# A change to a kernel

A Trainium2 kernel in raw Bass. Each change is traced through the code before it is run; then its result is given, and at the end why.

## The inputs

From the reference program:

~~~python
D_MODEL = 1024
BATCH = 1
SEQ = 512
DEPTH = 1
N_HEADS = 16
HEAD_DIM = 64
N_KV = 4
GROUP = N_HEADS // N_KV
ROPE_DIM = HEAD_DIM // 4
ROPE_THETA = 500000.0
CMP_BLOCK = 32
CMP_STRIDE = 16
CMP_HIDDEN = 4 * HEAD_DIM
SEL_BLOCK = 64
SEL_TOPK = 16
WINDOW = 512
Q_BLOCK = 128
CONV_DIM = D_MODEL
CONV_WIDTH = 31
D_FF = ((8 * D_MODEL // 3 + 255) // 256) * 256
EPS = 1e-6
SPLIT_SIZES = [N_HEADS * HEAD_DIM] + [N_KV * HEAD_DIM] * 6 + [3 * N_HEADS, CONV_DIM, CONV_DIM, D_MODEL, D_MODEL]
IN_COLS = sum(SPLIT_SIZES)
_first_inputs = first_inputs
_narrow_inputs = first_inputs
POOL_WINDOWS = (2, 4, 8, 16)
N_POOL_GROUPS = 4
POOL_WIDTH = D_MODEL // 2
POOL_GROUP = POOL_WIDTH // N_POOL_GROUPS
POOL_OUT_GROUP = D_MODEL // N_POOL_GROUPS
DN_HEADS = 8
DN_HEAD_DIM = 128
DN_WIDTH = DN_HEADS * DN_HEAD_DIM
CONV_K = 4
CHUNK = 64
D_FF_2 = 4 * D_MODEL
PLE_DIM = 256
LN_EPS = 1e-5
RMS_EPS = 1e-6
L2_EPS = 1e-6
DEEPNORM_ALPHA = (2.0 * DEPTH) ** 0.25
QKV_WIDTH = 3 * DN_WIDTH
def setup_inputs(seed=0):
    out = dict(first_inputs(seed))
    for name, value in second_inputs(seed + 1).items():
        if name != "x":
            out[name + "_2"] = value
    for name, value in third_inputs(seed + 2).items():
        if name != "x":
            out[name + "_3"] = value
    return out
def setup_inputs(seed=0):
    import zlib
    import numpy as np
    out = dict(_drawn_inputs(seed))
    spreads = {}
    factors = {'g_mix_3': 2.69, 'g_pe_3': 19.821, 'sinks_3': 4.763, 'rel_bias_3': 4.497}
    for name, (base, spread) in spreads.items():
        noise = np.random.default_rng([zlib.crc32(name.encode()), seed]).standard_normal(out[name].shape)
        drawn = base * np.exp(spread * noise) if base else spread * noise
        out[name] = __import__('jax').numpy.asarray(drawn.astype(out[name].dtype))
    for name, factor in factors.items():
        out[name] = (out[name] * factor).astype(out[name].dtype)
    return out
~~~

## The kernel

This version passes the check below. Parts that the changes do not touch are left out, as marked.

~~~python
import math
from contextlib import ExitStack
import numpy as np
import concourse.bass as bass
from concourse import mybir
F32 = mybir.dt.float32
F32R = mybir.dt.float32r
I32 = mybir.dt.int32
ALU = mybir.AluOpType
ACT = mybir.ActivationFunctionType
AX = mybir.AxisListType
P = 128
S = 512
D = 1024
KT = D // P
TT = S // P
# ... lines 17 to 30 stand in the diff
       + [(f"{n}_{q}_2", 8) for q in range(4) for n in ("up", "down")] + [("ple_2", 8)],
    3: [("qk_3", 12), ("kb_3", 1), ("v_3", 5), ("gate_a_3", 8), ("gate_b_3", 8), ("up_3", 8), ("w_o_3", 8)]
       + [(f"{n}_{q}_3", 8) for q in range(4) for n in ("up", "down")] + [("ple_3", 10)],
}
def plan(blocks):
    first, count, n = {}, {}, 0
# ... lines 37 to 85 left out
    first = (m % 2 == 1) & (k == m - 1)
# ... lines 87 to 99 left out
def build(nc, t, out, blocks=(1, 2, 3)):
    ctx = ExitStack()
    FIRST, COUNT, LAST, n_units = plan(blocks)
    with ctx:
# ... lines 104 to 107 left out
        psum = ctx.enter_context(nc.psum_tensor("bank", [P, 8 * 512], F32))
        bank = [psum[:, 512 * i:512 * i + 512] for i in range(8)]
        raw = sb("raw", [P, 2, 1024])
        w_hi = sb("w_hi", [P, 2, KT, P], F32R)
        w_lo = sb("w_lo", [P, 2, KT, P], F32R)
        X = sb("X", [P, KT, S])
        with nc.sbuf_tensor("act_f", [P, 4 * KT * S], F32) as act_f:
# ... lines 115 to 118 left out
        MASKS = 3 * P + TT * NC2 + 2 * NKV * NC2
        with nc.sbuf_tensor("big_r", [P, BIG], F32R) as big_r:
            pass
        big = sb("big", [P, BIG])
        cols = sb("cols", [P, N_COLS])
        cst = sb("cst", [P, N_CONSTS])
        tmp = sb("tmp", [P, 4, S])
        stat = sb("stat", [P, 2, S])
        edge = sb("edge", [P, 24])
        HI, LO = (act[:, 0, 0], act[:, 1, 0]), (act[:, 0, 1], act[:, 1, 1])
        EMB = big_r[:, 2 * P:2 * P + 4 * S].rearrange("p (x c t) -> p x c t", x=2, t=S)
        HI, LO = HI + (EMB[:, 0],), LO + (EMB[:, 1],)
        A, B, E = 0, 1, 2
        def col(block, name, i=0, n=1):
            return cols[:, bass.ds(COLS[block][0][name] + i, n)]
        def const(block, name, n=1, i=0):
            at = CONSTS[block][0][name] + i
            return cst[:, at:at + n]
        def edge_col(name, k):
            return edge[:, bass.ds(COLS[2][0][name] + k, 1)]
        ident, ones = const(1, "ident", 128), const(1, "ones", 128)
        IDENT_R, CAUSAL_R, CAUSAL_2R = big_r[:, 0:P], big_r[:, P:2 * P], big_r[:, P:3 * P]
        CMP_MASK_R = big_r[:, 3 * P:3 * P + TT * NC2]
        KC_R = big_r[:, 3 * P + TT * NC2:MASKS].rearrange("p (x g n) -> p x g n", x=2, g=NKV)
# ... lines 143 to 145 left out
        def score_tile(n):
            kw = (n % 4 + 1) * P
# ... lines 148 to 159 left out
        Z = region(KT * ZW).rearrange("p (c t) -> p c t", t=ZW)
        Z_OUT = Z[:, :, TAPS - 1:]
        QUERIES = big_r[:, at[0]:at[0] + 16 * S].rearrange("p (h t) -> p h t", t=S)
        QK = region(16 * S).rearrange("p (c t) -> p c t", t=S)
# ... lines 164 to 172 left out
        SCR = region(4 * S)
        COS, SIN = SCR[:, 0:S], SCR[:, S:2 * S]
# ... lines 175 to 179 left out
        VC_T = region(NKV * DH)
        O_TOK = region(2 * S).rearrange("p (b q n) -> p b q n", b=2, q=TT)
        CW2K = region(2 * P).rearrange("p (c d) -> p c d", c=2)
        CW2V = region(2 * DH).rearrange("p (c d) -> p c d", c=2)
        CST = region(4)
        CMP_FACTOR = region(8).rearrange("p (b q) -> p b q", b=2)
        MX = region(4).rearrange("p (b k) -> p b k", b=2)
# ... lines 187 to 192 stand in the diff
        QKV_T = QKV[:, :, PAD:]
        OUT2 = QKV_T[:, 16:24]
        Z_GATE, GATE_B2 = QKV_T[:, 0:8], QKV_T[:, 8:16]
# ... lines 196 to 198 left out
        U_POOL = region(4 * (S + 16)).rearrange("p (c t) -> p c t", t=S + 16)
# ... lines 200 to 240 left out
        w_loaded = [sem("w_loaded_even"), sem("w_loaded_odd")]
        w_hi_ready, w_lo_ready = sem("w_hi_ready"), sem("w_lo_ready")
        mm_done = sem("mm_done")
        act_read, dve_read = sem("act_read"), sem("dve_read")
# ... lines 245 to 249 left out
        pad_cleared, conv_tap, conv_done = sem("pad_cleared"), sem("conv_tap"), sem("conv_done")
        rope_table, swapped, roped = sem("rope_table"), sem("swapped"), sem("roped")
        pair_keys_in, x_back, out_stored = sem("pair_keys_in"), sem("x_back"), sem("out_stored")
        blocks_made, hidden_ready, cmp_sum, cmp_ready = (
            sem("blocks_made"), sem("hidden_ready"), sem("cmp_sum"), sem("cmp_ready"))
        qk_done, neg_ready, exp_done, tr_done, pt_act, pv_done, merged = (
            sem(n) for n in ("qk_done", "neg_ready", "exp_done", "tr_done", "pt_act", "pv_done", "merged"))
        pads_zero, combined, o_turned, gates_open, attn_gated = (
            sem(n) for n in ("pads_zero", "combined", "o_turned", "gates_open", "attn_gated"))
        raw_kept, q_hi_made, q_lo_made, k_hi_made, k_lo_made, kc_hi_made = (
# ... lines 260 to 271 left out
        rope_sin, o_read = sem("rope_sin"), sem("o_read")
        early_in, pivot_ready, pivot_made, shifted, eps_ready, eps_added = (
            sem(n) for n in ("early_in", "pivot_ready", "pivot_made", "shifted", "eps_ready", "eps_added"))
# ... lines 275 to 277 left out
        tok_tr, tok_kept = sem("tok_tr"), sem("tok_kept")
# ... lines 279 to 296 left out
            def add(self, k, n=1):
                self[k] = self[k] + n
                return self[k]
# ... lines 300 to 312 left out
        def _(pool):
            if 1 in blocks:
                pool.memset(Z[:, :, 0:TAPS - 1], 0.0).then_inc(pad_cleared, 1)
            def low_half(U, u):
                pool.wait_ge(w_hi_ready, U + 1)
                pool.tensor_tensor(w_lo[:, u], raw[:, u].rearrange("p (k n) -> p k n", k=KT),
                                   w_hi[:, u].bitcast(F32), ALU.subtract).then_inc(w_lo_ready, 1)
            def low_halves(a, b):
                with pool.Fori(a // 2, b // 2) as i:
                    for u in range(2):
                        low_half(2 * i + u, u)
            def decay_arguments(h):
# ... lines 325 to 332 left out
                pool.tensor_tensor(d, d, GC[:, :, h:h + 1].to_broadcast([P, TT, P]), ALU.subtract).then_inc(rb_step, 1)
                pool.wait_ge(rb_step, 3 * h + 1)
                pool.tensor_tensor(d, d, const(2, "mask", 128).unsqueeze(1).to_broadcast([P, TT, P]), ALU.add).then_inc(rb_step, 1)
# ... lines 336 to 339 left out
                                   ALU.add).then_inc(rb_masked, 1)
            if 2 not in blocks:
                low_halves(0, n_units)
# ... lines 343 to 349 stand in the diff
                decay_arguments(1)
                for h in range(1, 9):
                    if h < 8:
                        pool.wait_ge(qg_ready, h + 1)
                    low_half(heads + 2 * h, 0)
                    if h + 1 < 8:
                        decay_arguments(h + 1)
                    low_half(heads + 2 * h + 1, 1)
# ... lines 358 to 360 left out
                for n, zeros in enumerate((VP[:, 0::2, :, DH:P], VP[:, 1::2, :, 0:DH], VW[:, 0::2, :, DH:P], VW[:, 1::2, :, 0:DH])):
                    low_half(early + n, n % 2)
                    pool.memset(zeros, 0.0).then_inc(pads_zero, 1)
                low_halves(early + 4, late)
                pool.wait_ge(mm_done, FIRST["ple_2"] + 6)
                pool.wait_ge(w_lo_ready, late)
                for n, (rows, parity, tiles) in enumerate(((slice(DH, P), 0, slice(0, 4)), (slice(DH, P), 0, slice(5, 8, 2)),
                                                           (slice(0, DH), 1, slice(0, 4)), (slice(0, DH), 1, slice(5, 8, 2)))):
                    pool.memset(KEYS3[rows, parity, tiles], 0.0).then_inc(pads_zero, 1)
                    pool.wait_ge(pads_zero, 3 + 5 + n)
                low_halves(late, n_units)
        @block.scalar
        def _(a):
            c = Count()
            def link(ins):
                ins.then_inc(act_step, 1)
                a.wait_ge(act_step, c.add("step"))
# ... lines 378 to 383 left out
                    a.dma_start(cols[:], t["cols"][b - 1]).then_inc(params_in, 16)
            def split_hi(U, u):
# ... lines 386 to 391 stand in the diff
            def tables(name):
                a.preload_act_table_set(name)
            LOG_EXP, SIGMOID, SILU = "natural_log_exp_and_others", "sigmoid_and_others", "silu_and_others"
            def rstd(to=1, dst=None):
                a.wait_ge(var_ready, c.add("var"))
                link(a.activation(stat[:, 0], stat[:, 0], ACT.Ln))
                a.activation(stat[:, to] if dst is None else dst, stat[:, 0], ACT.Exp, scale=-0.5).then_inc(rstd_ready, 1)
            def shifted_rstd():
                a.wait_ge(mean_ready, 1 + c.add("shifted_mean"))
                a.activation(stat[:, 0], bank[6][:], ACT.Square, scale=1.0 / D).then_inc(delta_squared, 1)
# ... lines 402 to 405 left out
            def norm_out(gain, bias, dst, extra=None, between=lambda k: None):
                base = c["x_normed"]
                for k in range(KT):
                    a.wait_ge(x_scaled, base + k + 1)
                    if extra is None:
                        a.activation(HI[dst][:, k], X[:, k], ACT.Identity, bias=bias(k), scale=gain(k)).then_inc(hi_made, 1)
                    a.activation(X[:, k], X[:, k], ACT.Identity, bias=bias(k), scale=gain(k)).then_inc(x_normed, 1)
                    if extra is not None:
                        a.wait_ge(x_normed, base + k + 1)
# ... lines 415 to 430 left out
            def loop(name, epilogue=None, begun=False):
                first, n = FIRST[name], COUNT[name]
                def two(i, begun=False):
                    for u in range(2):
                        s = (first + u) % 2
                        if u or not begun:
                            split_hi(first + 2 * i + u + 1, 1 - s)
                        if epilogue:
                            epilogue(i, u, first + 2 * i + u, s)
# ... lines 440 to 443 left out
            def stage_with_operand(name, block, gain, dst, to=1):
                base, next_unit = c["dve_read"], FIRST[name] + KT + 1
# ... lines 446 to 458 left out
            def stage_with_shifted_sums(name):
                base = c["dve_read"]
                tables(LOG_EXP)
                for k in range(KT + 1):
                    if k < KT:
                        split_hi(FIRST[name] + k + 1, (FIRST[name] + k + 1) % 2)
                    if k:
                        j = k - 1
                        a.wait_ge(dve_read, base + j + 1)
                        if j:
                            a.wait_ge(eps_added, j)
                        a.activation(tmp[:, 0], X[:, j], ACT.Square, scale=math.sqrt(1e-5)).then_inc(eps_ready, 1)
                        a.wait_ge(shifted, j + 1)
                        if j >= 2:
                            a.wait_ge(sq_added, (KT - 1) * (c["sq"] // KT) + j - 1)
                        a.activation(tmp[:, 1], SHIFTED_1[:, j], ACT.Square).then_inc(sq_ready, 1)
# ... lines 475 to 486 stand in the diff
                        if k >= 2:
                            a.wait_ge(tok_tr, base + k - 1)
                        a.activation(stat[:, k % 2], bank[U % 2][:], func(k)).then_inc(act_read, 1)
                    if k >= 1:
                        a.wait_ge(tok_tr, base + k)
                        for to, which in dst(k - 1):
                            ins = a.copy(to, bank[6 + (k - 1) % 2].rearrange("p (q n) -> p q n", q=TT)[:, :, which])
                        ins.then_inc(tok_kept, 1)
                c.add("read", n if copied else 0)
                c.add("tok", n)
# ... lines 497 to 504 left out
            def scaled_gate(func):
                base = c["gate_scaled"]
                def epilogue(i, u, U, s):
                    if u == 0:
                        a.wait_ge(gate_scaled, base + i + 1)
                        a.activation(tmp[:, 2], tmp[:, 2], func).then_inc(act_read, 1)
                return epilogue
            def embedding_gates(b):
                base, scaled = c["added"], c["gate_scaled"]
# ... lines 514 to 552 left out
            def block_1():
# ... lines 554 to 557 left out
                a.wait_ge(w_loaded[0], 16)
                a.copy(w_hi[:, 0].rearrange("p k n -> p (k n)"), raw[:, 0]).then_inc(w_hi_ready, 1)
                rstd(dst=bank[7][:])
                for k in range(KT):
                    a.wait_ge(full_made, k + 1)
                    a.copy(HI[A][:, k], QK[:, k]).then_inc(hi_made, 1)
                    if k == 1:
                        split_hi(1, 1)
                gated("conv_gate", ACT.Sigmoid, True)
                split_hi(FIRST["qk"] + 1, (FIRST["qk"] + 1) % 2)
                a.wait_ge(rope_table, 1)
# ... lines 569 to 598 stand in the diff
                        a.wait_ge(q_lo_made, min(8 - 2 * c, 7))
                    for h in (2 * c, 2 * c + 1):
                        hi, _, raw_q = query_parts(h)
                        ins = a.copy(hi, raw_q)
                    ins.then_inc(q_hi_made, 1)
                def keys_high(g):
                    for j in range(2):
                        for half in range(2):
# ... lines 607 to 627 stand in the diff
                def keep_gate(p, at):
                    a.wait_ge(mm_done, FA + p + 1)
                    a.copy(GA[:, p], at).then_inc(act_read, 1)
                for p in range(2):
                    split_hi(FA + p + 1, (FA + p + 1) % 2)
# ... lines 633 to 636 left out
                def silus(first, end, base):
                    tables(SILU)
                    for k in range(first, end):
                        a.wait_ge(centered, base + KT + k + 1)
                        if k >= 2:
                            a.wait_ge(lo_made, KT + k - 1)
                        a.activation(tmp[:, k % 2], Z_OUT[:, k], ACT.Silu, bias=col(1, "conv_nb", k),
                                     scale=col(1, "conv_ng", k)).then_inc(full_made, 1)
                def exps(n):
                    b, kw = n % 2, (n % 4 + 1) * P
# ... lines 647 to 654 left out
                def keep_pt(n):
# ... lines 656 to 659 left out
                    kw = (qt + 1) * P
# ... lines 661 to 682 left out
                base = c["centered"]
# ... lines 684 to 1035 left out
        def _(v):
            c = Count()
            def link(ins):
                ins.then_inc(dve_step, 1)
                v.wait_ge(dve_step, c.add("step"))
# ... lines 1041 to 1231 left out
            def scaled_operands(name, dst):
                first, n = FIRST[name], COUNT[name] // 2
                reads, used, made = c["act_read"], c["dve_read"], c["made"]
                with v.Fori(0, n) as i:
# ... lines 1236 to 1244 left out
                    hi = HI[dst][:, bass.ds(i, 1), :].rearrange("p a t -> p (a t)")
                    lo = LO[dst][:, bass.ds(i, 1), :].rearrange("p a t -> p (a t)")
# ... lines 1247 to 1253 left out
            def block_1():
# ... lines 1255 to 1276 left out
                parts = [6.28125, 0.0019340515136718750]
# ... lines 1278 to 1281 left out
                def conv_gate(i):
                    g = 2 * i + 1
                    v.wait_ge(act_read, i + 1)
                    v.wait_ge(mm_done, FIRST["conv_gate"] + g + 1)
                    v.tensor_tensor(Z_OUT[:, i], bank[1][:], tmp[:, 2], ALU.mult).then_inc(dve_read, 1)
                def conv_taps(first, end, acc_of):
                    for n in range(first, end):
                        i, j, b = n // (2 * TAPS), n % (2 * TAPS) // 2, n % 2
                        k = 2 * i + b
                        src, acc, w = Z[:, k, j:j + S], acc_of(b), col(1, "conv_w", TAPS * k + j)
                        if j:
                            v.wait_ge(conv_tap, 2 * (TAPS - 1) * i + 2 * j + b - 1)
                        else:
                            v.wait_ge(dve_read, k + 1)
                            if i:
                                v.wait_ge(conv_done, 2 * i + b - 1)
                        if j == 0:
                            v.tensor_scalar(acc, src, w, col(1, "conv_b", k), ALU.mult, ALU.add).then_inc(conv_tap, 1)
                        elif j < TAPS - 1:
                            v.scalar_tensor_tensor(acc, src, w, acc, ALU.mult, ALU.add).then_inc(conv_tap, 1)
                        else:
                            v.scalar_tensor_tensor(src, src, w, acc, ALU.mult, ALU.add).then_inc(conv_done, 1)
                in_psum = lambda b: bank[4 + b][:]
                def last_taps(k, first, end, acc):
                    for j in range(first, end):
# ... lines 1307 to 1312 stand in the diff
                            v.scalar_tensor_tensor(acc, src, w, acc, ALU.mult, ALU.add).then_inc(conv_tap, 1)
                        else:
                            v.scalar_tensor_tensor(src, src, w, acc, ALU.mult, ALU.add).then_inc(conv_done, 1)
                EARLY, PER_GATE = KT * TAPS * 3 // 4, 13
                for i in range(KT):
                    conv_gate(i)
                    if i == 1:
                        v.wait_ge(pad_cleared, 1)
# ... lines 1321 to 1355 stand in the diff
                for i in range(8):
                    v.wait_ge(q_hi_made, i + 1)
                    for h in (14 - 2 * i, 15 - 2 * i):
# ... lines 1359 to 1365 stand in the diff
                for dst, name, width in ((IDENT_R, "ident", P), (CAUSAL_R, "causal", P), (CAUSAL_2R[:, P:], "causal", P),
                                         (CMP_MASK_R.rearrange("p (q n) -> p q n", q=TT)[:, :, 0:NCMP], "cmp_mask", TT * NCMP)):
                    src = const(1, name, width)
                    v.tensor_copy(dst, src if width == P else src.rearrange("p (q n) -> p q n", q=TT)).then_inc(masks_made, 1)
                v.wait_ge(kc_hi_made, 1)
                v.tensor_tensor(KC_R[:, 1, :, 0:NCMP], bank[6][:, 0:124].rearrange("p (g n) -> p g n", g=NKV),
                                KC_R[:, 0, :, 0:NCMP].bitcast(F32), ALU.subtract).then_inc(cmp_ready, 1)
                for g in range(NKV):
                    for j in range(2):
                        for half in range(2):
                            own = key_half(g, 0, j, g % 2).bitcast(F32)
                            v.wait_ge(k_hi_made, 4 * g + 2 * j + 2)
                            v.tensor_tensor(key_half(g, 1, j, half), key_raw(g, j), own, ALU.subtract).then_inc(k_lo_made, 1)
# ... lines 1379 to 1397 left out
                def compressed_shift(h):
# ... lines 1399 to 1403 left out
                    v.tensor_tensor(PC[:, :, 0:NCMP], sc, per_row(CST), ALU.subtract).then_inc(c_shifted, 1)
                def compressed_sum(h):
                    to = CMP_FACTOR[:, h % 2]
                    v.wait_ge(c_exp, h + 1)
                    link(v.tensor_reduce(to, PC[:, :, 0:NCMP], AX.X, ALU.add))
                    link(v.reciprocal(to, to))
                    link(v.tensor_tensor(to, to, V_TOK[:, 4, :, h:h + 1].rearrange("p q a -> p (q a)"), ALU.mult))
# ... lines 1411 to 1417 stand in the diff
                compressed_sum(0)
                for n in range(N + 3):
                    if n >= 3:
                        combine(n - 3)
                    if n + 1 < N:
                        maxima(n + 1)
                    if n % 4 == 1 and n // 4 + 1 < NH:
# ... lines 1425 to 1432 stand in the diff
                v.wait_ge(o_read, 8)
                v.wait_ge(conv_done, KT)
# ... lines 1435 to 1438 left out
                for k in range(KT):
                    v.tensor_tensor(Z_OUT[:, k], Z_OUT[:, k], stat[:, 1], ALU.mult).then_inc(centered, 1)
# ... lines 1441 to 1444 left out
                with v.Fori(0, 4) as i:
                    for u in range(2):
                        n = 2 * i + u
                        z = Z[:, bass.ds(n, 1), TAPS - 1:].rearrange("p a t -> p (a t)")
                        hi = HI[A][:, bass.ds(n, 1), :].rearrange("p a t -> p (a t)")
                        lo = LO[A][:, bass.ds(n, 1), :].rearrange("p a t -> p (a t)")
                        g = GA[:, bass.ds(n, 1), :].rearrange("p a t -> p (a t)")
                        v.tensor_tensor(g, g, TURNED[:, bass.ds(n, 1), :].rearrange("p a t -> p (a t)"), ALU.mult).then_inc(attn_gated, 1)
# ... lines 1453 to 1476 left out
            def squared_relu(name, dst, scaled=False):
# ... lines 1478 to 1480 left out
                with v.Fori(0, 4) as i:
                    for u in range(2):
# ... lines 1483 to 1497 left out
                        hi = HI[dst][:, bass.ds(n, 1), :].rearrange("p a t -> p (a t)")
                        lo = LO[dst][:, bass.ds(n, 1), :].rearrange("p a t -> p (a t)")
# ... lines 1500 to 1905 left out
        def _(pe):
            c = Count()
            def three(o, l_hi, l_lo, r_hi, r_lo, start, stop):
                pe.matmul(o, l_hi, r_hi, start=start, stop=False)
                pe.matmul(o, l_hi, r_lo, start=False, stop=False)
                return pe.matmul(o, l_lo, r_hi, start=False, stop=stop)
# ... lines 1912 to 1917 left out
            def unit(U, s, dst, nk=KT, made=None, before_last=None, to=None):
                pe.wait_ge(w_lo_ready, U + 1)
                for k in range(nk):
                    if before_last and k == nk - 1:
                        before_last()
                    if made is not None:
                        pe.wait_ge(lo_made, made + k + 1)
                    ins = three(bank[s if to is None else to][:], w_hi[:, s, k], w_lo[:, s, k], HI[dst][:, k], LO[dst][:, k],
                                k == 0, k == nk - 1)
                ins.then_inc(mm_done, 1)
            def banks_free():
                pe.wait_ge(act_read, c["act_read"])
                pe.wait_ge(dve_read, c["dve_read"])
                if c["gate_scaled"]:
                    pe.wait_ge(gate_scaled, c["gate_scaled"])
# ... lines 1933 to 1972 left out
            def pivot(ready, value, src):
                def begin():
# ... lines 1975 to 1977 left out
            def single(name, reader, dst, nk=KT, fresh=False, pivot=None, paired=False):
                first, key = FIRST[name], "act_read" if reader is act_read else "dve_read"
                base = c[key]
                banks_free()
                def two(i, before_last=None):
                    for u in range(2):
                        pe.wait_ge(reader, base + 2 * i + (u - 1 if base + u else 0))
                        unit(first + 2 * i + u, (first + u) % 2, dst, nk, c["made"] if fresh and u == 0 else None,
                             before_last if u else None)
                begin = 0
                if pivot is not None:
                    two(0, pivot)
                    begin = 1
                if paired:
                    pair_fresh(name, dst)
                    begin = 1
                with pe.Fori(begin, COUNT[name] // 2) as i:
                    two(i)
                c.add(key, COUNT[name])
                if fresh:
                    c.add("made", nk)
            def pairs(name, even=0, odd=0, fresh=None):
# ... lines 2000 to 2002 left out
                def two(i):
                    pe.wait_ge(act_read, abase + i)
                    unit(first + 2 * i, first % 2, even, made=c["made"] if fresh == even else None)
                    pe.wait_ge(dve_read, dbase + i)
                    unit(first + 2 * i + 1, (first + 1) % 2, odd, made=c["made"] if fresh == odd != even else None)
# ... lines 2008 to 2015 left out
            def token_major(name, n, between=lambda k: None, reader=act_read):
                tok, key = c["tok"], "act_read" if reader is act_read else "dve_read"
                for k in range(n + 1):
                    if k < n:
                        U = FIRST[name] + k
                        pe.wait_ge(reader, c[key] + max(k - 1, 0))
                        unit(U, U % 2, A)
                        between(k)
                    if k >= 1:
                        pe.wait_ge(reader, c[key] + k)
                        if tok + k > 2:
                            pe.wait_ge(tok_kept, tok + k - 2)
                        for q in range(TT):
                            ins = pe.transpose(bank[6 + (k - 1) % 2][:, q * P:q * P + P], stat[:, (k - 1) % 2, q * P:q * P + P], ident)
                        ins.then_inc(tok_tr, 1)
                c.add(key, n)
                c.add("tok", n)
            def block_1():
                pe.wait_ge(early_in, 32)
# ... lines 2035 to 2067 stand in the diff
                        ins = pe.matmul(bank[7][0:NCMP, g * DH:(g + 1) * DH], HID[:, 1, mt, g * NCMP:(g + 1) * NCMP], CW2V[:, mt],
                                        start=mt == 0, stop=mt == 1)
                ins.then_inc(cmp_sum, 1)
                FA = FIRST["attn_gate"]
                banks_free()
                for p in range(2):
                    unit(FA + p, (FA + p) % 2, A)
# ... lines 2075 to 2127 left out
                def values(n):
# ... lines 2129 to 2139 left out
                    pe.matmul(o[:, 2], PCT[:, h % 2, qt * P:qt * P + P], VC_T[:, g * DH:(g + 1) * DH],
                              start=True, stop=True).then_inc(pv_done, 1)
                def turn_heads(hp):
                    pe.wait_ge(combined, 8 * hp + 8)
                    for q in range(TT):
                        ins = pe.transpose(bank[3][:, q * P:q * P + P], O_TOK[:, hp % 2, q], ident)
                    ins.then_inc(o_turned, 1)
                pe.wait_ge(act_read, c["act_read"] + 2)
# ... lines 2148 to 2153 stand in the diff
                for n in range(N + 2):
                    if n < 6 * KT:
                        gate_filler(n)
                    if 1 <= n <= N:
                        transposes(n - 1)
                    if n + 1 < N:
                        scores(n + 1)
                    if n % 4 == 0 and n // 4 + 1 < NH:
# ... lines 2162 to 2421 left out
            def block_3():
# ... lines 2423 to 2532 left out
                first, base = FIRST["up_3"], c["dve_read"]
# ... lines 2534 to 2557 left out
def units(w):
    K, N = w.shape
    n = -(-N // P)
    u = np.zeros((n, P, KT, P), np.float32)
    w = np.pad(w, ((0, 0), (0, n * P - N)))
    u[:, :, 0:K // P] = w.reshape(K // P, P, n, P).transpose(2, 1, 0, 3)
    return u.reshape(n, P, KT * P)
def interleave(*parts):
    return np.stack(parts, 1).reshape(-1, P, KT * P)
def embedding_units(gate, proj):
    four = proj.reshape(2, P, 2, 4, P).transpose(2, 1, 3, 0, 4).reshape(2, 1, P, KT * P)
    g = units(gate)
    return four[0], four[1], g
def vec(v):
    return np.asarray(v).reshape(-1, P).T
def stream_1(z):
# ... lines 2574 to 2582 stand in the diff
        parts.append(units(z["w_ffn_down"][a:b]))
    return parts
def stream_2(z):
    w = z["w_in_2"][0]
    edges = np.cumsum([0, D // 2, 3 * D, D, 16, D, D])
    pool, qkv, gz, ba, ga, gb = [units(w[:, a:b]) for a, b in zip(edges[:-1], edges[1:])]
    pw = z["pool_w_2"][0].reshape(4, P, 2, P).transpose(1, 0, 2, 3).reshape(1, P, KT * P)
    first, second, gates = embedding_units(z["ple_gate_w_2"][0], z["ple_proj_w_2"][0])
    parts = [pool, ba, qkv, pw, interleave(gz, gb), ga, units(z["w_out_2"][0]), first, second]
# ... lines 2592 to 2594 left out
def stream_3(z):
# ... lines 2596 to 2599 left out
    parts = [qa, ka, qb, kb, va, vb, ga, gb, up, units(z["w_o_3"][0])]
    for q in range(4):
        parts += [units(z["w_ff1_3"][0][:, q * D:(q + 1) * D]), units(z["w_ff2_3"][0][q * D:(q + 1) * D])]
    first, second, gates = embedding_units(z["w_pg_3"][0], z["w_pe_3"][0])
# ... lines 2604 to 2626 left out
def arrays_of(z, blocks=(1, 2, 3)):
    w2 = z["cmp_k_w2"].reshape(2, P, DH).transpose(1, 0, 2)
    parts = [u for b in blocks for u in {1: stream_1, 2: stream_2, 3: stream_3}[b](z)]
# ... lines 2630 to 2632 left out
    return {
        "w": np.concatenate(parts + [np.zeros((n, P, KT * P), np.float32)]),
        "cols": columns(z),
        "consts": constants(),
        "x": features_first(z["x"]),
        "p2": features_first(z["p_2"]),
        "p3": features_first(z["p_3"]),
# ... lines 2640 to 2645 stand in the diff
def bucket_of_distance():
    dist = 255 - np.arange(384)
    safe = np.maximum(dist, 1).astype(np.float32)
# ... lines 2649 to 2662 left out
~~~

## The check

Each version is built for the chip and then run in the instruction-level simulator with its race detector on. The run must end, and the outputs must be finite and agree with the reference within bounds. A version can fail by a data race, a semaphore race, a deadlock, NaN or inf, wrong values, a read of memory that it has not written, or a refusal by the build. The simulator fills memory that was never written with NaN and refuses most reads of bytes that still belong to an earlier tile.

## Change 1, to the kernel above

~~~diff
--- before.py
+++ after.py
@@ -17,14 +17,14 @@
 NH, DH, NKV = 16, 64, 4
 GROUP = NH // NKV
 TAPS = 31
-ROPED = [12, 13, 10, 11, 8, 9, 0, 1, 2, 3, 4, 5, 6, 7]
-SWAPS = ((2, 3, 4), (5, 6, 7), (8, 9), (10, 11), (12, 13))
+QK_ORDER = [12, 13, 14, 15, 8, 9, 10, 11, 0, 1, 2, 3, 4, 5, 6, 7]
+ROPED = [n for n in QK_ORDER if n < 14]
 NCMP = 31
 DFF1 = 2816
 NSLICE1 = DFF1 // P
 NEG = -1.0e30
 PLANS = {
-    1: [("conv_gate", 16), ("qk", 16), ("token_major", 5), ("compress", 8), ("attn_gate", 8), ("conv_merge_gate", 8), ("conv_out", 8),
+    1: [("conv_gate", 16), ("qk", 16), ("token_major", 5), ("compress", 4), ("attn_gate", 8), ("conv_merge_gate", 8), ("conv_out", 8),
         ("attn_out", 8),
         ("ffn_up_0", 16), ("ffn_down_0", 8), ("ffn_up_1", 16), ("ffn_down_1", 8), ("ffn_up_2", 12), ("ffn_down_2", 8)],
     2: [("pool_in", 4), ("beta_a", 1), ("qkv", 24), ("pool_w", 1), ("z_gate_b", 16), ("gate_a_2", 8), ("w_out_2", 8), ("proj_2", 2)]
@@ -187,6 +187,9 @@
         SUMS = region(8).rearrange("p (b k) -> p b k", b=4)
         FACTOR = region(2)
         HID = stat.rearrange("p a t -> p (a t)")[:, 0:4 * 124].rearrange("p (m c n) -> p m c n", m=2, c=2)
+        HID_T = stat[0:124, 1].rearrange("p (m n) -> p m n", m=2)
+        BLOCKS = act_f[:, 2 * KT * S:2 * KT * S + 4 * 8 * 124].rearrange("p (m c g n) -> p m c g n", m=2, c=16, g=NKV)
+        CW1K = act_f[:, 3 * KT * S:4 * KT * S].rearrange("p (c n) -> p c n", n=256)
         at[0] = 0
         PAD = 3
         QKV = region(24 * (S + PAD)).rearrange("p (c t) -> p c t", t=S + PAD)
@@ -343,7 +346,14 @@
             else:
                 heads, end = FIRST["pool_w"], FIRST["pool_w"] + 18
                 assert heads % 2 == 0
-                low_halves(0, heads)
+                whole, rest = FIRST["compress"], FIRST["attn_gate"]
+                low_halves(0, whole - 1)
+                low_half(whole - 1, 0)
+                for U in range(whole, rest):
+                    pool.wait_ge(mm_done, U + 1)
+                    pool.memset(w_lo[:, U % 2, 0, U - whole:U - whole + 1].bitcast(F32), 0.0).then_inc(w_lo_ready, 1)
+                low_half(rest, 1)
+                low_halves(rest + 1, heads)
                 low_half(heads, 0)
                 decay_arguments(0)
                 low_half(heads + 1, 1)
@@ -386,6 +396,10 @@
                 a.wait_ge(w_loaded[u], (U - u) * 8 + 16)
                 a.wait_ge(mm_done, U - 1)
                 a.copy(w_hi[:, u].rearrange("p k n -> p (k n)"), raw[:, u]).then_inc(w_hi_ready, 1)
+            def pass_hi(U, u):
+                a.wait_ge(mm_done, min(U - 1, FIRST["compress"]))
+                n = U - FIRST["compress"]
+                a.copy(w_hi[:, u, 0, n:n + 1], ident[:, 0:1]).then_inc(w_hi_ready, 1)
             def split_rest(done):
                 for U in range(done, n_units):
                     split_hi(U, U % 2)
@@ -475,12 +489,12 @@
                 c.add("sq", KT)
                 c.add("shifted", KT)
                 c.add("dve_read", KT)
-            def token_major(name, n, dst, func=lambda k: ACT.Copy, between=lambda k: None, copied=True):
+            def token_major(name, n, dst, func=lambda k: ACT.Copy, between=lambda k: None, copied=True, whole=False):
                 base = c["tok"]
                 for k in range(n + 1):
                     if k < n:
                         U = FIRST[name] + k
-                        split_hi(U + 1, (U + 1) % 2)
+                        (pass_hi if whole and k == n - 1 else split_hi)(U + 1, (U + 1) % 2)
                         between(k)
                     if k < n and copied:
                         a.wait_ge(mm_done, U + 1)
@@ -569,30 +583,28 @@
                 link(a.activation(COS, SIN, ACT.Abs))
                 a.activation(SIN, SIN, ACT.Sin).then_inc(rope_table, 1)
                 a.activation(COS, COS, ACT.Sin, bias=const(1, "half_pi"), scale=-1.0).then_inc(rope_table, 1)
-                def keep_qk(begin, end, scale):
-                    first = FIRST["qk"]
-                    def two(i, begun=False):
-                        for u in range(2):
-                            U, s = first + 2 * i + u, (first + u) % 2
-                            if u or not begun:
-                                split_hi(U + 1, 1 - s)
-                            a.wait_ge(mm_done, U + 1)
-                            a.activation(QK[:, bass.ds(2 * i + u, 1), :].rearrange("p a t -> p (a t)"), bank[s][:], ACT.Copy,
-                                         scale=scale).then_inc(act_read, 1)
-                    if begin == 0:
-                        two(0, True)
-                    with a.Fori(max(begin, 1), end) as i:
-                        two(i)
-                keep_qk(0, 4, DH ** -0.5)
-                keep_qk(4, 8, 1.0)
+                a.wait_ge(rope_table, 3)
+                a.copy(bank[7][:], COS).then_inc(rope_table, 1)
+                def keys_weights(n):
+                    a.dma_start(CW1K[:, 4 * n:4 * n + 4].rearrange("p c n -> p (c n)"), t["cw1k"][:, 1024 * n:1024 * n + 1024])\
+                     .then_inc(early_in, 16)
+                def pairs_of_positions(m, g):
+                    src = QK[(g % 2) * DH:(g % 2) * DH + DH, 12 + 2 * m + g // 2, :]
+                    a.dma_start(X[0:DH, 4 * m + g, :], src).then_inc(pair_keys_in, 16)
+                    a.dma_start(X[DH:P, 4 * m + g, 0:S - 1], src[:, 1:S]).then_inc(pair_keys_in, 16)
+                for j, chunk in enumerate(QK_ORDER):
+                    U = FIRST["qk"] + j
+                    if j:
+                        split_hi(U + 1, (U + 1) % 2)
+                    a.wait_ge(mm_done, U + 1)
+                    a.activation(QK[:, chunk], bank[U % 2][:], ACT.Copy, scale=DH ** -0.5 if chunk < 8 else 1.0).then_inc(act_read, 1)
+                    if 4 <= j < 8:
+                        a.wait_ge(roped, 2)
+                        for g in (2 * (j % 2), 2 * (j % 2) + 1):
+                            pairs_of_positions((j - 4) // 2, g)
+                    if j >= 8 and j % 2 == 0:
+                        keys_weights((j - 8) // 2)
                 c.add("read", 16)
-                def pairs_of_positions():
-                    a.wait_ge(roped, 2)
-                    for m in range(2):
-                        for g in range(NKV):
-                            src = QK[(g % 2) * DH:(g % 2) * DH + DH, 12 + 2 * m + g // 2, :]
-                            a.dma_start(X[0:DH, 4 * m + g, :], src).then_inc(pair_keys_in, 16)
-                            a.dma_start(X[DH:P, 4 * m + g, 0:S - 1], src[:, 1:S]).then_inc(pair_keys_in, 16)
                 def query_high(c):
                     a.wait_ge(raw_kept, 2)
                     if c <= 3:
@@ -607,21 +619,32 @@
                             a.copy(key_half(g, 0, j, half), key_raw(g, j)).then_inc(k_hi_made, 1)
                 tables(SIGMOID)
                 token_major("token_major", 5, lambda k: [(V_TOK[:, k], slice(0, P))],
-                            lambda k: ACT.Sigmoid if k == 4 else ACT.Copy, lambda k: pairs_of_positions() if k == 0 else None)
+                            lambda k: ACT.Sigmoid if k == 4 else ACT.Copy,
+                            lambda k: [query_high(n) for n in ((), (), (7, 6), (5, 4), (3, 2))[k]], whole=True)
                 tables(SILU)
-                for k in range(8):
-                    U = FIRST["compress"] + k
-                    split_hi(U + 1, (U + 1) % 2)
-                    if k % 2:
-                        m, mt = k // 4, k // 2 % 2
-                        a.wait_ge(mm_done, U + 1)
-                        a.activation(HID[:, m, mt], bank[2 + k // 2][:, 0:124], ACT.Silu).then_inc(hidden_ready, 1)
-                    query_high(7 - k)
+                def hidden_by_position(m):
+                    a.activation(HID_T[:, m], bank[6 + m][0:124, 0:256], ACT.Silu).then_inc(hidden_ready, 1)
+                def hidden_turned(m):
+                    a.copy(HID[:, m].rearrange("p c n -> p (c n)"), bank[2 + m][:, 0:248]).then_inc(hidden_ready, 1)
+                FC = FIRST["compress"]
+                for k in range(1, 4):
+                    pass_hi(FC + k, (FC + k) % 2)
+                query_high(1)
+                query_high(0)
+                a.wait_ge(cmp_sum, 1)
+                hidden_by_position(0)
+                a.wait_ge(cmp_sum, 2)
+                hidden_turned(0)
+                a.wait_ge(pads_zero, 3)
+                a.wait_ge(cmp_sum, 3)
+                a.copy(KC_R[:, 0, :, 0:NCMP], bank[6][:, 0:124].rearrange("p (g n) -> p g n", g=NKV)).then_inc(kc_hi_made, 1)
+                a.wait_ge(mm_done, FC + 4)
+                hidden_by_position(1)
+                split_hi(FC + 4, FC % 2)
+                a.wait_ge(cmp_sum, 4)
+                hidden_turned(1)
                 tables(LOG_EXP)
-                a.wait_ge(pads_zero, 3)
-                a.wait_ge(cmp_sum, 1)
-                a.copy(KC_R[:, 0, :, 0:NCMP], bank[6][:, 0:124].rearrange("p (g n) -> p g n", g=NKV)).then_inc(kc_hi_made, 1)
-                a.wait_ge(cmp_sum, 2)
+                a.wait_ge(cmp_sum, 5)
                 a.copy(VC_T[0:NCMP, :], bank[7][0:NCMP, 0:NKV * DH]).then_inc(cmp_ready, 1)
                 FA = FIRST["attn_gate"]
                 a.wait_ge(blocks_made, 4)
@@ -1307,6 +1330,8 @@
                         src, w = Z[:, k, j:j + S], col(1, "conv_w", TAPS * k + j)
                         if j:
                             v.wait_ge(conv_tap, (TAPS - 1) * k + j)
+                        else:
+                            v.wait_ge(conv_done, k)
                         if j == 0:
                             v.tensor_scalar(acc, src, w, col(1, "conv_b", k), ALU.mult, ALU.add).then_inc(conv_tap, 1)
                         elif j < TAPS - 1:
@@ -1321,35 +1346,35 @@
                     if 1 <= i < KT - 1:
                         conv_taps(PER_GATE * (i - 1), PER_GATE * i, in_psum)
                 c.add("dve_read", 8)
-                conv_taps(PER_GATE * (KT - 2), EARLY, in_psum)
-                v.wait_ge(rope_table, 3)
-                link(v.tensor_scalar(SIN, SIN, const(1, "rope_s"), None, ALU.mult))
-                def blocks_with_positions(m):
-                    full = tmp[:, 2:4].rearrange("p a t -> p (a t)")[:, 0:8 * 124]
+                taken = PER_GATE * (KT - 2)
+                def blocks_with_positions(m, half):
                     v.wait_ge(pair_keys_in, 16 * 16)
-                    for half in range(2):
-                        for j in range(8):
-                            at_j = 2 * (8 * half + j)
-                            ins = v.tensor_scalar(full.rearrange("p (c g n) -> p c g n", c=8, g=NKV)[:, j],
-                                                  X[:, 4 * m:4 * m + 4, at_j:at_j + 16 * 30 + 1:16],
-                                                  col(1, "cmp_pos", 16 * m + 8 * half + j), None, ALU.add)
-                        link(ins)
-                        at_c = 2048 * m + 8 * half * 124
-                        hi = HI[B].rearrange("p c t -> p (c t)")[:, at_c:at_c + 8 * 124]
-                        lo = LO[B].rearrange("p c t -> p (c t)")[:, at_c:at_c + 8 * 124]
-                        link(v.tensor_copy(hi, full))
-                        v.tensor_tensor(lo, full, hi.bitcast(F32), ALU.subtract).then_inc(blocks_made, 1)
-                        v.wait_ge(blocks_made, 2 * m + half + 1)
-                for k, chunk in enumerate(ROPED):
+                    for j in range(8 * half, 8 * half + 8):
+                        ins = v.tensor_scalar(BLOCKS[:, m, j], X[:, 4 * m:4 * m + 4, 2 * j:2 * j + 16 * 30 + 1:16],
+                                              col(1, "cmp_pos", 16 * m + j), None, ALU.add)
+                    ins.then_inc(blocks_made, 1)
+                    v.wait_ge(blocks_made, 2 * m + half + 1)
+                def rope(k):
+                    chunk, swapped_k = ROPED[k], bank[2 + k % 2][:]
                     v.wait_ge(swapped, k + 1)
-                    v.tensor_tensor(tmp[:, k % 2], bank[2 + k % 2][:], SIN, ALU.mult).then_inc(rope_sin, 1)
-                    link(v.tensor_tensor(QK[:, chunk], QK[:, chunk], COS, ALU.mult))
+                    v.tensor_tensor(swapped_k, swapped_k, SIN, ALU.mult).then_inc(rope_sin, 1)
+                    link(v.tensor_tensor(QK[:, chunk], QK[:, chunk], bank[7][:] if k < 12 else COS, ALU.mult))
                     v.wait_ge(rope_sin, k + 1)
-                    v.tensor_tensor(QK[:, chunk], QK[:, chunk], tmp[:, k % 2], ALU.add).then_inc(roped, 1)
-                    if k == 7:
-                        blocks_with_positions(0)
-                    if k == 11:
-                        blocks_with_positions(1)
+                    v.tensor_tensor(QK[:, chunk], QK[:, chunk], swapped_k, ALU.add).then_inc(roped, 1)
+                for j in range(16):
+                    if j == 1:
+                        v.wait_ge(rope_table, 4)
+                        link(v.tensor_scalar(SIN, SIN, const(1, "rope_s"), None, ALU.mult))
+                    with_rope = j >= 2 and QK_ORDER[j - 2] < 14
+                    if with_rope:
+                        rope(ROPED.index(QK_ORDER[j - 2]))
+                    if 10 <= j < 14:
+                        blocks_with_positions((j - 10) // 2, j % 2)
+                    n = 7 - 3 * with_rope - 4 * (10 <= j < 14)
+                    conv_taps(taken, taken + n, in_psum)
+                    taken += n
+                rope(12)
+                rope(13)
                 v.tensor_copy(K_RAW, QK[:, 8:12]).then_inc(raw_kept, 1)
                 v.tensor_copy(Q_RAW, QK[:, 0]).then_inc(raw_kept, 1)
                 v.wait_ge(raw_kept, 2)
@@ -1359,7 +1384,9 @@
                         hi, lo, raw_q = query_parts(h)
                         ins = v.tensor_tensor(lo, raw_q, hi.bitcast(F32), ALU.subtract)
                     ins.then_inc(q_lo_made, 1)
-                    last_taps(KT - 2, 4 * i, min(4 * i + 4, TAPS), tmp[:, 0])
+                    n = -(-(EARLY - taken) // (8 - i))
+                    conv_taps(taken, taken + n, in_psum)
+                    taken += n
                 v.wait_ge(tok_kept, 5)
                 for q in range(TT):
                     link(v.tensor_scalar(V_TOK[:, 4, q, 0:NH], V_TOK[:, 4, q, 0:NH], const(1, "cmp_valid", 1, q), None, ALU.mult))
@@ -1411,7 +1438,7 @@
                 def keep_heads(hp):
                     v.wait_ge(o_turned, hp + 1)
                     v.tensor_copy(TURNED[:, hp], bank[3]).then_inc(o_read, 1)
-                N = NH * TT
+                N, taken = NH * TT, 0
                 v.wait_ge(pads_zero, 3)
                 compressed_shift(0)
                 maxima(0)
@@ -1425,8 +1452,10 @@
                         compressed_shift(n // 4 + 1)
                     if n % 4 == 3 and n // 4 + 1 < NH:
                         compressed_sum(n // 4 + 1)
-                    if n < TAPS:
-                        last_taps(KT - 1, n, n + 1, stat[:, 1])
+                    if n < 48:
+                        for j in range(taken, taken + 1 + (n % 4 == 0) + (n in (2, 6))):
+                            last_taps(KT - 2 + j // TAPS, j % TAPS, j % TAPS + 1, stat[:, 1])
+                        taken = j + 1
                     if n >= 12 and (n - 12) % 8 == 0:
                         keep_heads((n - 12) // 8)
                 keep_heads(7)
@@ -2035,33 +2064,53 @@
                 sum_squares()
                 pairs("conv_gate")
                 pe.wait_ge(params_in, c.add("params", 16 * 5))
-                single("qk", act_read, A)
-                banks_free()
                 def swap(k):
                     if k >= 2:
                         pe.wait_ge(roped, k - 1)
                     pe.matmul(bank[2 + k % 2][:], const(1, "swap", 128), QK[:, ROPED[k]], start=True, stop=True).then_inc(swapped, 1)
-                swap(0)
-                swap(1)
-                token_major("token_major", 5, lambda k: [swap(n) for n in SWAPS[k]])
+                first, base = FIRST["qk"], c["act_read"]
+                banks_free()
+                for j in range(16):
+                    pe.wait_ge(act_read, base + max(j - 1, 0))
+                    unit(first + j, (first + j) % 2, A)
+                    if j and QK_ORDER[j - 1] < 14:
+                        pe.wait_ge(act_read, base + j)
+                        swap(ROPED.index(QK_ORDER[j - 1]))
+                c.add("act_read", 16)
+                token_major("token_major", 5, lambda k: swap(13) if k == 0 else None)
+                def turn_hidden(m):
+                    for mt in range(2):
+                        ins = pe.transpose(bank[2 + m][:, mt * 124:(mt + 1) * 124], HID_T[:, m, mt * P:mt * P + P], ident[0:124, 0:124])
+                    ins.then_inc(cmp_sum, 1)
+                def one_chunk(m, n, w):
+                    if n % 8 == 0:
+                        pe.wait_ge(blocks_made, 2 * m + n // 8 + 1)
+                    return pe.matmul(bank[6 + m][0:124, 0:256], BLOCKS[:, m, n].rearrange("p g n -> p (g n)"), w,
+                                     start=n == 0, stop=n == 15)
+                def values_part(k):
+                    U = FIRST["compress"] + k
+                    pe.wait_ge(w_loaded[U % 2], (U - U % 2) * 8 + 16)
+                    for n in range(4):
+                        ins = one_chunk(1, 4 * k + n, raw[:, U % 2, 256 * n:256 * n + 256])
+                    ins.then_inc(mm_done, 1)
+                pe.wait_ge(tok_kept, 5)
+                values_part(0)
+                values_part(1)
+                pe.wait_ge(early_in, 32 + 64)
+                for n in range(16):
+                    ins = one_chunk(0, n, CW1K[:, n])
+                ins.then_inc(cmp_sum, 1)
+                values_part(2)
                 pe.wait_ge(roped, 14)
-                pe.wait_ge(conv_done, KT * 3 // 4)
-                for k in range(8):
-                    U = FIRST["compress"] + k
-                    s, m, half = U % 2, k // 4, k % 2
-                    pe.wait_ge(w_lo_ready, U + 1)
-                    pe.wait_ge(blocks_made, 2 * m + half + 1)
-                    for kt in range(KT):
-                        at_c = 2048 * m + (8 * half + kt) * 124
-                        hi = HI[B].rearrange("p c t -> p (c t)")[:, at_c:at_c + 124]
-                        lo = LO[B].rearrange("p c t -> p (c t)")[:, at_c:at_c + 124]
-                        ins = three(bank[2 + k // 2][:, 0:124], w_hi[:, s, kt], w_lo[:, s, kt], hi, lo,
-                                    half == 0 and kt == 0, half == 1 and kt == KT - 1)
-                    ins.then_inc(mm_done, 1)
+                pe.wait_ge(hidden_ready, 1)
+                turn_hidden(0)
+                values_part(3)
                 pe.wait_ge(hidden_ready, 2)
                 for mt in range(2):
                     ins = pe.matmul(bank[6][:, 0:124], CW2K[:, mt], HID[:, 0, mt], start=mt == 0, stop=mt == 1)
                 ins.then_inc(cmp_sum, 1)
+                pe.wait_ge(hidden_ready, 3)
+                turn_hidden(1)
                 pe.wait_ge(hidden_ready, 4)
                 for g in range(NKV):
                     for mt in range(2):
@@ -2148,6 +2197,7 @@
                 pe.wait_ge(tok_kept, 5)
                 pe.wait_ge(masks_made, 4)
                 pe.wait_ge(q_lo_made, 8)
+                pe.wait_ge(conv_done, KT * 3 // 4)
                 N = NH * TT
                 compressed_scores(0)
                 scores(0)
@@ -2574,9 +2624,8 @@
     w = z["w_in"]
     edges = np.cumsum([0] + [NH * DH] + [NKV * DH] * 6 + [3 * NH] + [D] * 4)
     q, kc, vc, ks, vs, kw, vw, ng, ua, ub, ga, gc = [units(w[:, a:b]) for a, b in zip(edges[:-1], edges[1:])]
-    parts = [interleave(ub, ua), q, ks, kw, kc, vc, vs, vw, ng]
-    for w1 in (z["cmp_k_w1"], z["cmp_v_w1"]):
-        parts.append(interleave(units(w1[0:D]), units(w1[D:2 * D])))
+    parts = [interleave(ub, ua), kc, vc, ks, kw, q, vs, vw, ng]
+    parts.append(np.asarray(z["cmp_v_w1"]).reshape(4, 4, P, 256).transpose(0, 2, 1, 3).reshape(4, P, KT * P))
     parts += [ga, gc, units(z["w_conv_out"]), units(z["w_out"])]
     for a, b in ((0, D), (D, 2 * D), (2 * D, DFF1)):
         parts.append(interleave(units(z["w_ffn_gate"][:, a:b]), units(z["w_ffn_up"][:, a:b])))
@@ -2640,6 +2689,7 @@
         "pos": np.ascontiguousarray(np.broadcast_to(z["positions"].reshape(1, S), (P, S))),
         "cw2k": np.ascontiguousarray(np.concatenate([w2, w2], 2)),
         "cw2v": np.ascontiguousarray(z["cmp_v_w2"].reshape(2, P, DH).transpose(1, 0, 2)),
+        "cw1k": np.ascontiguousarray(z["cmp_k_w1"].reshape(16, P, 256).transpose(1, 0, 2).reshape(P, 4096)),
         "rel": np.ascontiguousarray(z["rel_bias_3"]),
         "bucket": bucket_of_distance(),
     }
~~~

### Trace

1. Hunks in order.
- QK_ORDER is added, ROPED is redefined, SWAPS is removed, and compress goes from 8 to 4 units.
- HID_T is `stat[0:124, 1]`. BLOCKS and CW1K are F32 views of act_f quarters 2 and 3, the places of HI[B] and LO[B].
- Pool takes units 37..40 by small memsets of w_lo. Scalar gets pass_hi, and token_major a `whole` flag.
- Scalar qk loop is unrolled. COS is copied to bank 7. The pair DMAs move into it, the new cw1k DMAs (early_in) are issued in it, and query_high 7 to 2 move into token_major. The hidden layer uses banks 6, 7, 2, 3, hidden_ready and cmp_sum up to 5.
- Vector: rope works in place in banks 2/3, blocks go to BLOCKS, and taps are redistributed. last_taps covers channels 6 and 7 in `stat[:, 1]`.
- PE: unrolled qk with swaps, F32 compress matmuls straight from raw and CW1K. The conv_done wait moves.
- Host: stream order and array cw1k.

2. Shapes. BLOCKS has 4·8·124 = 3968 columns, and 2·16·4 leaves n = 31, within 4096. CW1K is 16·256 = 4096. HID_T is [124, 2, 256]. HID is 496 columns inside `stat[:, 0]`. Matmul lhsT [128,124] and rhs [128,256], both F32, give [124,256], half a bank. The transpose of [124,128] with `ident[0:124, 0:124]` gives [128,124] at columns 0 and 124, and the copy reads 248. All legal.

3. Host order. kc, vc, ks, kw, q meet QK_ORDER 12,13 / 14,15 / 8,9 / 10,11 / 0..7. cw1k `reshape(16, P, 256)` puts row chunk n beside BLOCKS[:, m, n], whose partitions 0..63 hold position 2n and 64..127 position 2n+1. The v array `(4,4,P,256).transpose(0,2,1,3)` puts chunk 4k+n at raw columns 256n. Values agree.

4. Unit counts. FIRST: conv_gate 0, qk 16, token_major 32, compress 37, attn_gate 41. `heads` falls by 4, so parity holds. Pool: low_halves(0, 36), unit 36, four memsets, low_half(41, 1), low_halves(42, heads). Each unit gives one w_lo_ready. Scalar gives w_hi_ready for 37 in token_major k = 4, for 38..40 in the range(1,4) loop, and for 41 by `split_hi(FC + 4, FC % 2)` with u = 1. Nothing is missed.

5. Can raw be reloaded under the PE? values_part(0) reads raw[1], and its last matmul makes mm_done 38. Pool waits for 38 before w_lo_ready 38. The loading waits are left out; if they go by w_lo_ready as low_half requires, unit 39 loads after the read. The PE's waits are (37-1)·8+16 = 304 = 19 odd loads, then 320 even, 320 odd, 336 even. The counts fit.

6. pass_hi overwrites w_hi without a load wait. Unit 37 in slot 1 waits mm_done 36, so unit 35 is finished, and PE had waited w_lo_ready 36, so Pool's read is finished too. Units 38..40 wait for 37. Columns 0..3 are distinct. The Pool memset comes after mm_done U+1. Ordered.

7. qk loop. PE at j waits act_read base+j-1, writes bank U%2, then waits base+j before swapping chunk j-1. j=1: swap 0; j=2: swap 1; j=3,4: none; j=5: swap 2; j=15: swap 12 (roped 11). Swap 13 comes in token_major k=0 after act_read base+16. Vector ropes 0,1 at j=2,3, 2..5 at 6..9, 6..11 at 10..15, then 12 and 13. Scalar at j=4 waits roped 2, which needs only swaps from PE j=1,2. No cycle.

8. DMA sources 14 and 15 are never roped; does roped 2 cover them? No, and issue on the scalar queue orders nothing. But at j=6 scalar waited for mm_done of unit 22, and PE had waited act_read base+5 before that unit, so the activations of j=0..4 have completed, chunks 14 and 15 among them. Chunks 12 and 13 are covered by roped 2. There are 4·2·2 = 16 DMAs, and vector waits 256 before its block reads from j=10 on, which reach column 510 of X, inside 0..510.

9. Bank 7. `rstd(dst=bank[7][:])` served full_made, and scalar waited for all 8. COS is copied after rope_table 3, and vector waits 4. Ropes 0..11 read it. The next PE writer is the k=2 transpose in token_major, after swap(13), which waited roped 12. Ropes 12 and 13 read COS in SBUF. No bank conflict. Each rope instruction has at most one PSUM input, as the Trainium skill's PSUM page requires for VectorE. Swap k waits roped k-1, so bank 2+k%2 is free.

10. Query moves. query_high(7) waits raw_kept 2, after ropes and blocks, so the QK chunks under the wide queries are done with. query_high(3) waits q_lo_made 2, (2) waits 4, (1) waits 6, (0) waits 7. Each needs no more q_hi_made than was already given (4 before (3)). Scalar k=2 waits on swap(13), issued by PE at k=0. No deadlock. query_parts is left out.

11. Compress order. PE: tok_kept 5 frees banks 6 and 7; parts 0 and 1 go into bank 7; early_in 96 = 32 + 4·16, the full count; m=0 chunks into bank 6, cmp_sum 1; part 2; hidden_ready 1, turn into bank 2, cmp_sum 2; part 3, mm_done 41; hidden_ready 2, KC, cmp_sum 3; hidden_ready 3, turn, 4; hidden_ready 4, VC, 5. Scalar gives 1 after cmp_sum 1, 2 after cmp_sum 2, KC copy after 3, 3 after mm_done 41, 4 after cmp_sum 4. Its split of unit 41 needs mm_done 40 only. Both sides advance. The open group in bank 7 shares its bank with nobody until stop. Groups in banks 6 and 2 clear only their own banks' bits. KC rewrites bank 6 after hidden_by_position(0) read it.

12. stat. Token staging ends with tok_tr 5, which scalar waited before writing HID_T and HID. last_taps first writes `stat[:, 1]` after compressed_sum(0), whose c_exp depends on compressed_scores, issued by PE after turn_hidden(1). The scalar's other stat users during n = 31..47 are left out in part.

13. Taps. taken starts at 78. The loop adds 14+8+14+16+0+8 = 60, reaching 138; eight times 6 reaches 186 = EARLY, channels 0..5 whole. Then 48 + 12 + 2 = 62 taps for 6 and 7. Channel 6, j=0 waits conv_done 6; j=1 waits conv_tap 181 = 180 + 1. Channel 7, j=0 waits conv_done 7, which protects the accumulator. Banks 4 and 5 stay with the taps; compress left them, and PE waits conv_done 6 before compressed_scores.

14. CW1K on LO[B]. The DMA starts at qk j=8; conv_gate and qk read only A. Earlier uses of B in block 1 are not printed. The later wait on cmp_sum 5 covers scalar's writes over B. The PE's first early_in wait of 32 is long past before new increments are issued, since mm_done of qk units precedes them.

15. Weighing. No printed line breaks an order, count or shape. The riskiest new access is PE reading raw directly, closed by Pool's `pool.wait_ge(mm_done, U + 1)` before w_lo_ready. Next is bank 7 as a COS store, closed by swap(13)'s wait on roped 12. What remains is in unprinted lines: early users of B, stat users in the attention loop, the load waits. The forecast is that the version passes.

Verdict before the run: it passes the check (chance of passing: 77 in 100).

### Result

The version passed the check. It also gave the right result on a Trainium2 chip.

## Why change 1 passed

A near version failed with a data race:

~~~text
RaceCondition: Single-core race (core 0)
READ(big) without proper synchronization with prior op WRITE(big) which is Activation instruction #56, but this READ is only synchronized with Activation instructions through #54.
Prior Instruction I-448 : ACT Activation out=[dt.float32@big_set+15856:[[21592, 128], [1, 512]]] in=[dt.float32@big_set+15856:[[21592, 128], [1, 512]], dt.float32@cst_set+642:[[1553, 128], [1, 1]], -1, 0] func=ActivationFunctionType.Sin  update:S[rope_table]++1
Current Instruction I-449 : ACT TensorCopy out=[dt.float32@bank_set+3584:[[4096, 128], [1, 512]]] in=[dt.float32@big_set+15856:[[21592, 128], [1, 512]]]  update:S[rope_table]++1
~~~

From that version to this one:

~~~diff
--- before.py
+++ after.py
@@ -584,4 +584,5 @@
                 a.activation(SIN, SIN, ACT.Sin).then_inc(rope_table, 1)
                 a.activation(COS, COS, ACT.Sin, bias=const(1, "half_pi"), scale=-1.0).then_inc(rope_table, 1)
+                a.wait_ge(rope_table, 3)
                 a.copy(bank[7][:], COS).then_inc(rope_table, 1)
                 def keys_weights(n):
~~~

The most exposed new access is scalar's own read of COS. The new `a.copy(bank[7][:], COS)` directly follows the activation that writes COS, on the same engine. Queue order does not make that result visible: the message demands synchronization with Activation #56 and finds it only through #54. The VectorE skill page likewise reports a ScalarE accumulator output read stale by the next op without a semaphore. That is a related case, not this pair.

The line that holds it is `a.wait_ge(rope_table, 3)`. The earlier `a.wait_ge(rope_table, 1)` accounts for the first count, SIN's `ACT.Sin` gives the second and COS's `ACT.Sin` the third. So 3 means COS is written. The near version lacks only this line, and its message names exactly the pair I-448 (Sin on COS) and I-449 (TensorCopy into the bank tensor).

The copy then gives the fourth count, and vector waits `v.wait_ge(rope_table, 4)` before ropes 0 to 11 read `bank[7][:]`. In the kernel before the change no such copy is printed. Vector was the reader, behind its own `v.wait_ge(rope_table, 3)`.

The trace in hindsight. The forecast was right. Step 9 touches the deciding place with "COS is copied after rope_table 3, and vector waits 4", but never says that writer and reader share one engine and that queue order would not suffice. Step 15 ranks the PE reads of raw first, and the near run shows the COS copy was the tighter spot. Steps 5, 10, 12, 14 and 15 leaned partly on left-out lines: the load waits, `query_parts`, the stat users and the early users of B. The simulator pass settles these for the check. The chip run gave right values.

To carry over. When a change adds a ScalarE instruction that reads what the preceding ScalarE instruction wrote, look for a semaphore wait that counts that write, since order on the engine's queue is not enough for the race detector.
